# DeltaNet stage: gate cumulative sums for later batches formed from GpSimd-prepared operands in the `mt` slots and one wide matmul

A Trainium2 kernel in raw Bass, reviewed for correctness before it was run.

## The reference

~~~python
import math
import jax
import jax.numpy as jnp
from jax import lax
import numpy as np
D_MODEL = 1024
BATCH = 1
SEQ = 512
DEPTH = 1
MIX_WIDTH = D_MODEL // 2
DN_HEADS = 4
DN_DIM = MIX_WIDTH // DN_HEADS
DN_CONV = 5
CHUNK = 64
POOL_WINDOWS = (2, 4, 8, 16)
POOL_GROUPS = 4
POOL_DIM = MIX_WIDTH // POOL_GROUPS
ML_HEADS = 4
ML_V_DIM = MIX_WIDTH // ML_HEADS
ML_QK_DIM = ML_V_DIM // 2
N_BRANCH = 3
N_EXPERTS = 32
N_GROUPS = 8
EXPERTS_PER_GROUP = N_EXPERTS // N_GROUPS
TOP_K = 2
D_EXPERT = D_MODEL // 2
MOE_BLOCK = 128
LN_EPS = 1e-5
NORM_EPS = 1e-6
SPLITS = (3 * MIX_WIDTH,
          MIX_WIDTH,
          2 * DN_HEADS,
          2 * DN_HEADS,
          MIX_WIDTH,
          ML_HEADS * ML_QK_DIM,
          ML_HEADS * ML_QK_DIM,
          MIX_WIDTH,
          MIX_WIDTH,
          2 * ML_HEADS,
          2 * ML_HEADS,
          N_BRANCH * D_MODEL)
D_IN_PROJ = sum(SPLITS)
kernel_name = 'hybrid_gdn_pool_mlstm_grouped_moe_encoder'
def layer_norm(x, g, b):
    xf = x.astype(jnp.float32)
    mu = jnp.mean(xf, -1, keepdims=True)
    var = jnp.mean(jnp.square(xf - mu), -1, keepdims=True)
    return ((xf - mu) * lax.rsqrt(var + LN_EPS) * g.astype(jnp.float32) + b.astype(jnp.float32)).astype(x.dtype)
def head_rms_norm(h, w):
    h = h * lax.rsqrt(jnp.mean(h * h, -1, keepdims=True) + NORM_EPS)
    return h.reshape(h.shape[0], h.shape[1], -1) * w
def head_layer_norm(h, w):
    h = h - jnp.mean(h, -1, keepdims=True)
    h = h * lax.rsqrt(jnp.mean(h * h, -1, keepdims=True) + NORM_EPS)
    return h.reshape(h.shape[0], h.shape[1], -1) * w
def l2norm(x):
    return x * lax.rsqrt(jnp.sum(x * x, -1, keepdims=True) + NORM_EPS)
def centred_depthwise_conv(x, w):
    width, ch = w.shape
    pad = width // 2
    return lax.conv_general_dilated(x, w[:, None, :], window_strides=(1,), padding=[(pad, pad)],
                                    dimension_numbers=('NWC', 'WIO', 'NWC'), feature_group_count=ch)
def tri_masks(n):
    ones = jnp.ones((n, n), dtype=bool)
    return jnp.tril(ones), jnp.tril(ones, -1)
def gated_delta_rule(q, k, v, beta, g):
    nb, nh, ns, dk = q.shape
    dv = v.shape[-1]
    nc = ns // CHUNK
    q, k, v = (t.reshape(nb, nh, nc, CHUNK, -1) for t in (q, k, v))
    beta, g = (t.reshape(nb, nh, nc, CHUNK) for t in (beta, g))
    incl, strict = tri_masks(CHUNK)
    gc = jnp.cumsum(g, axis=-1)
    decay = jnp.exp(jnp.where(incl, gc[..., :, None] - gc[..., None, :], -jnp.inf))
    kb = k * beta[..., None]
    m = jnp.where(strict, jnp.einsum('bhnid,bhnjd->bhnij', kb, k) * decay, 0.0)
    a_mat = m + jnp.eye(CHUNK, dtype=m.dtype)
    rhs = jnp.concatenate([v * beta[..., None], kb * jnp.exp(gc)[..., None]], axis=-1)
    sol = lax.linalg.triangular_solve(a_mat, rhs, left_side=True, lower=True, unit_diagonal=True)
    u, w = sol[..., :dv], sol[..., dv:]
    g_last = gc[..., -1]
    k_dec = k * jnp.exp(g_last[..., None] - gc)[..., None]
    def step(state, inp):
        w_n, u_n, kd_n, gl_n = inp
        v_new = u_n - jnp.einsum('bhlk,bhkv->bhlv', w_n, state)
        state_next = state * jnp.exp(gl_n)[..., None, None] + jnp.einsum('bhlk,bhlv->bhkv', kd_n, v_new)
        return state_next, (state, v_new)
    xs = tuple(jnp.moveaxis(t, 2, 0) for t in (w, u, k_dec, g_last))
    s0 = jnp.zeros((nb, nh, dk, dv), jnp.float32)
    _, (states, v_new) = lax.scan(step, s0, xs)
    states = jnp.moveaxis(states, 0, 2)
    v_new = jnp.moveaxis(v_new, 0, 2)
    attn = jnp.einsum('bhnid,bhnjd->bhnij', q, k) * decay
    o = (jnp.einsum('bhnld,bhndv->bhnlv', q * jnp.exp(gc)[..., None], states)
         + jnp.einsum('bhnij,bhnjv->bhniv', attn, v_new))
    return o.reshape(nb, nh, ns, dv)
def mlstm_chunkwise(q, k, v, i_pre, f_pre):
    nb, nh, ns, dqk = q.shape
    dv = v.shape[-1]
    nc = ns // CHUNK
    q, k, v = (t.reshape(nb, nh, nc, CHUNK, -1) for t in (q, k, v))
    i_pre, f_pre = (t.reshape(nb, nh, nc, CHUNK) for t in (i_pre, f_pre))
    incl, _ = tri_masks(CHUNK)
    bc = jnp.cumsum(jax.nn.log_sigmoid(f_pre), axis=-1)
    b_last = bc[..., -1]
    d_log = jnp.where(incl, bc[..., :, None] - bc[..., None, :] + i_pre[..., None, :], -jnp.inf)
    lw = b_last[..., None] - bc + i_pre
    a_max = jnp.max(lw, -1)
    wgt = jnp.exp(lw - a_max[..., None])
    c_chunk = jnp.einsum('bhnl,bhnld,bhnle->bhnde', wgt, k, v)
    n_chunk = jnp.einsum('bhnl,bhnld->bhnd', wgt, k)
    def step(carry, inp):
        c, nv, m = carry
        cc, ncv, am, bl = inp
        m_new = jnp.maximum(bl + m, am)
        sp = jnp.exp(bl + m - m_new)
        sc = jnp.exp(am - m_new)
        c_new = c * sp[..., None, None] + cc * sc[..., None, None]
        n_new = nv * sp[..., None] + ncv * sc[..., None]
        return (c_new, n_new, m_new), (c, nv, m)
    init = (jnp.zeros((nb, nh, dqk, dv), jnp.float32), jnp.zeros((nb, nh, dqk), jnp.float32),
            jnp.zeros((nb, nh), jnp.float32))
    xs = tuple(jnp.moveaxis(t, 2, 0) for t in (c_chunk, n_chunk, a_max, b_last))
    _, (c_prev, n_prev, m_prev) = lax.scan(step, init, xs)
    c_prev, n_prev, m_prev = (jnp.moveaxis(t, 0, 2) for t in (c_prev, n_prev, m_prev))
    inter_log = bc + m_prev[..., None]
    m_out = jnp.maximum(inter_log, jnp.max(d_log, -1))
    s = jnp.einsum('bhnid,bhnjd->bhnij', q, k) * jnp.exp(d_log - m_out[..., None])
    inter = jnp.exp(inter_log - m_out)
    num = (inter[..., None] * jnp.einsum('bhnld,bhnde->bhnle', q, c_prev)
           + jnp.einsum('bhnij,bhnje->bhnie', s, v))
    den = inter * jnp.einsum('bhnld,bhnd->bhnl', q, n_prev) + jnp.sum(s, -1)
    h = num / jnp.maximum(jnp.abs(den), jnp.exp(-m_out))[..., None]
    return h.reshape(nb, nh, ns, dv)
def bidirectional(fn, shared, fwd_gates, bwd_gates):
    flip = lambda t: jnp.flip(t, axis=2)
    y_f = fn(*shared, *fwd_gates)
    y_b = fn(*[flip(t) for t in shared], *[flip(t) for t in bwd_gates])
    return y_f + flip(y_b)
def multiscale_pool(u, w_group, scale):
    nb, ns, _ = u.shape
    cs = jnp.concatenate([jnp.zeros((nb, 1, MIX_WIDTH), u.dtype), jnp.cumsum(u, axis=1)], axis=1)
    pos = jnp.arange(ns)
    outs = []
    for gi, win in enumerate(POOL_WINDOWS):
        lo = jnp.clip(pos - win // 2, 0, ns)
        hi = jnp.clip(pos + win // 2, 0, ns)
        cg = cs[:, :, gi * POOL_DIM:(gi + 1) * POOL_DIM]
        mean = (cg[:, hi] - cg[:, lo]) / (hi - lo).astype(u.dtype)[None, :, None]
        outs.append(mean - u[:, :, gi * POOL_DIM:(gi + 1) * POOL_DIM])
    p = jnp.stack(outs, axis=2)
    y = jnp.einsum('bsgc,gcd->bsgd', p, w_group).reshape(nb, ns, MIX_WIDTH)
    return y * scale
def hybrid_mixer(h, w_in, dn_conv_w, dn_a_log, dn_dt_bias, dn_norm_w, pool_w, pool_scale,
                 ml_gate_b, ml_norm_w, w_branch, w_out):
    nb, ns, _ = h.shape
    f32 = jnp.float32
    idx = [int(c) for c in np.cumsum(SPLITS)[:-1]]
    proj = h @ w_in
    (dn_qkv, dn_z, dn_a, dn_b, pool_u, ml_q, ml_k, ml_v, ml_o, ml_i, ml_f,
     gate_pre) = jnp.split(proj, idx, axis=-1)
    heads = lambda t, nh: t.astype(f32).reshape(nb, ns, nh, -1).transpose(0, 2, 1, 3)
    dir_gates = lambda t: t.astype(f32).reshape(nb, ns, 2, -1).transpose(2, 0, 3, 1)
    qkv = jax.nn.silu(centred_depthwise_conv(dn_qkv.astype(f32), dn_conv_w.astype(f32)))
    dq, dk, dv = jnp.split(qkv, 3, axis=-1)
    dq = l2norm(heads(dq, DN_HEADS)) * DN_DIM ** -0.5
    dk = l2norm(heads(dk, DN_HEADS))
    dv = heads(dv, DN_HEADS)
    beta = jax.nn.sigmoid(dir_gates(dn_b))
    a_log = dn_a_log.astype(f32).reshape(2, 1, DN_HEADS, 1)
    dt_bias = dn_dt_bias.astype(f32).reshape(2, 1, DN_HEADS, 1)
    g = -jnp.exp(a_log) * jax.nn.softplus(dir_gates(dn_a) + dt_bias)
    o_dn = bidirectional(gated_delta_rule, (dq, dk, dv), (beta[0], g[0]), (beta[1], g[1]))
    y_dn = head_rms_norm(o_dn.transpose(0, 2, 1, 3), dn_norm_w.astype(f32)) * jax.nn.silu(dn_z.astype(f32))
    y_pool = multiscale_pool(pool_u.astype(f32), pool_w.astype(f32), pool_scale.astype(f32))
    mq = heads(ml_q, ML_HEADS)
    mk = heads(ml_k, ML_HEADS) * ML_QK_DIM ** -0.5
    mv = heads(ml_v, ML_HEADS)
    gb = ml_gate_b.astype(f32).reshape(2, 2, 1, ML_HEADS, 1)
    ig = dir_gates(ml_i) + gb[0]
    fg = dir_gates(ml_f) + gb[1]
    h_ml = bidirectional(mlstm_chunkwise, (mq, mk, mv), (ig[0], fg[0]), (ig[1], fg[1]))
    y_ml = head_layer_norm(h_ml.transpose(0, 2, 1, 3), ml_norm_w.astype(f32)) * jax.nn.sigmoid(ml_o.astype(f32))
    branches = jnp.stack([y_dn, y_pool, y_ml], axis=2).astype(h.dtype)
    y = jnp.einsum('bsrm,rmd->bsrd', branches, w_branch)
    gate = jax.nn.sigmoid(gate_pre.reshape(nb, ns, N_BRANCH, D_MODEL))
    merged = jnp.sum(gate * y, axis=2)
    return merged @ w_out
def route(h2, router_w, router_b):
    t = h2.shape[0]
    scores = jax.nn.sigmoid(h2.astype(jnp.float32) @ router_w.astype(jnp.float32))
    sel = (scores + router_b.astype(jnp.float32)).reshape(t, N_GROUPS, EXPERTS_PER_GROUP)
    group_score = jnp.sum(lax.top_k(sel, TOP_K)[0], axis=-1)
    grp = jnp.argmax(group_score, axis=-1)
    sel_in = sel[jnp.arange(t), grp]
    _, local = lax.top_k(sel_in, TOP_K)
    expert = grp[:, None] * EXPERTS_PER_GROUP + local
    w = jnp.take_along_axis(scores, expert, axis=1)
    return expert, w / jnp.sum(w, axis=-1, keepdims=True)
def moe_ffn(h, router_w, router_b, w1, w3, w2):
    nb, ns, d = h.shape
    t = nb * ns
    h2 = h.reshape(t, d)
    expert, gate = route(h2, router_w, router_b)
    a = t * TOP_K
    flat_e = expert.reshape(a)
    flat_tok = jnp.repeat(jnp.arange(t, dtype=jnp.int32), TOP_K)
    flat_w = gate.reshape(a)
    order = jnp.argsort(flat_e)
    e_sorted = flat_e[order]
    counts = jnp.bincount(flat_e, length=N_EXPERTS)
    padded = ((counts + MOE_BLOCK - 1) // MOE_BLOCK) * MOE_BLOCK
    start = jnp.cumsum(counts) - counts
    pend = jnp.cumsum(padded)
    pstart = pend - padded
    dest = pstart[e_sorted] + jnp.arange(a) - start[e_sorted]
    n_rows = a + N_EXPERTS * MOE_BLOCK
    n_blocks = n_rows // MOE_BLOCK
    row_tok = jnp.full((n_rows,), t, dtype=jnp.int32).at[dest].set(flat_tok[order])
    row_w = jnp.zeros((n_rows,), jnp.float32).at[dest].set(flat_w[order])
    block_expert = jnp.clip(jnp.searchsorted(pend, jnp.arange(n_blocks) * MOE_BLOCK, side='right'),
                            0, N_EXPERTS - 1)
    hp = jnp.concatenate([h2, jnp.zeros((1, d), h2.dtype)], axis=0)
    xb = hp[row_tok].reshape(n_blocks, MOE_BLOCK, d)
    def expert_block(args):
        xblk, e = args
        act = jax.nn.silu(xblk @ w1[e]) * (xblk @ w3[e])
        return act @ w2[e]
    yb = lax.map(expert_block, (xb, block_expert))
    y = yb.reshape(n_rows, d).astype(jnp.float32) * row_w[:, None]
    out = jnp.zeros((t + 1, d), jnp.float32).at[row_tok].add(y)[:t]
    return out.reshape(nb, ns, d).astype(h.dtype)
def setup_inputs(seed: int = 0) -> dict:
    key = jax.random.key(seed)
    ks = jax.random.split(key, 24)
    f32 = jnp.float32
    nrm = lambda i, shape, scale: jax.random.normal(ks[i], shape, f32) * scale
    out_scale = (8.0 * DEPTH) ** -0.25
    dt = jnp.exp(jax.random.uniform(ks[4], (DEPTH, 2 * DN_HEADS), f32, math.log(1e-3), math.log(1e-1)))
    dn_dt_bias = dt + jnp.log(-jnp.expm1(-dt))
    dn_a_log = jnp.log(jax.random.uniform(ks[5], (DEPTH, 2 * DN_HEADS), f32, 1.0, 16.0))
    f_bias = jnp.tile(jnp.linspace(3.0, 6.0, ML_HEADS, dtype=f32), (DEPTH, 2)) + nrm(6, (DEPTH, 2 * ML_HEADS), 0.1)
    i_bias = nrm(7, (DEPTH, 2 * ML_HEADS), 0.1)
    return {
        'x': nrm(0, (BATCH, SEQ, D_MODEL), 1.0),
        'ln_in_g': 1.0 + nrm(1, (D_MODEL,), 0.02),
        'ln_in_b': nrm(2, (D_MODEL,), 0.02),
        'w_in': nrm(3, (DEPTH, D_MODEL, D_IN_PROJ), D_MODEL ** -0.5),
        'dn_conv_w': nrm(8, (DEPTH, DN_CONV, 3 * MIX_WIDTH), DN_CONV ** -0.5),
        'dn_a_log': dn_a_log,
        'dn_dt_bias': dn_dt_bias,
        'dn_norm_w': 1.0 + nrm(9, (DEPTH, MIX_WIDTH), 0.02),
        'pool_w': nrm(10, (DEPTH, POOL_GROUPS, POOL_DIM, POOL_DIM), POOL_DIM ** -0.5),
        'pool_scale': 1.0 + nrm(11, (DEPTH, MIX_WIDTH), 0.02),
        'ml_gate_b': jnp.concatenate([i_bias, f_bias], axis=-1),
        'ml_norm_w': 1.0 + nrm(12, (DEPTH, MIX_WIDTH), 0.02),
        'w_branch': nrm(13, (DEPTH, N_BRANCH, MIX_WIDTH, D_MODEL), MIX_WIDTH ** -0.5),
        'w_out': nrm(14, (DEPTH, D_MODEL, D_MODEL), out_scale * D_MODEL ** -0.5),
        'ln_mix_g': 1.0 + nrm(15, (DEPTH, D_MODEL), 0.02),
        'ln_mix_b': nrm(16, (DEPTH, D_MODEL), 0.02),
        'router_w': nrm(17, (D_MODEL, N_EXPERTS), D_MODEL ** -0.5),
        'router_b': nrm(18, (N_EXPERTS,), 0.01),
        'moe_w1': nrm(19, (DEPTH, N_EXPERTS, D_MODEL, D_EXPERT), D_MODEL ** -0.5),
        'moe_w3': nrm(20, (DEPTH, N_EXPERTS, D_MODEL, D_EXPERT), D_MODEL ** -0.5),
        'moe_w2': nrm(21, (DEPTH, N_EXPERTS, D_EXPERT, D_MODEL), out_scale * D_EXPERT ** -0.5),
        'ln_ffn_g': 1.0 + nrm(22, (DEPTH, D_MODEL), 0.02),
        'ln_ffn_b': nrm(23, (DEPTH, D_MODEL), 0.02),
    }
def reference(x, ln_in_g, ln_in_b, w_in, dn_conv_w, dn_a_log, dn_dt_bias, dn_norm_w, pool_w, pool_scale,
              ml_gate_b, ml_norm_w, w_branch, w_out, ln_mix_g, ln_mix_b, router_w, router_b,
              moe_w1, moe_w3, moe_w2, ln_ffn_g, ln_ffn_b):
    alpha = (2.0 * DEPTH) ** 0.25
    h = layer_norm(x, ln_in_g, ln_in_b)
    for l in range(DEPTH):
        mix = hybrid_mixer(h, w_in[l], dn_conv_w[l], dn_a_log[l], dn_dt_bias[l], dn_norm_w[l],
                           pool_w[l], pool_scale[l], ml_gate_b[l], ml_norm_w[l], w_branch[l], w_out[l])
        h = layer_norm(alpha * h + mix, ln_mix_g[l], ln_mix_b[l])
        ffn = moe_ffn(h, router_w, router_b, moe_w1[l], moe_w3[l], moe_w2[l])
        h = layer_norm(alpha * h + ffn, ln_ffn_g[l], ln_ffn_b[l])
    return h
_drawn_inputs = setup_inputs
def setup_inputs(seed=0):
    import zlib
    import numpy as np
    out = dict(_drawn_inputs(seed))
    spreads = {}
    factors = {'dn_norm_w': 10.508,
     'pool_scale': 3.681,
     'ml_norm_w': 15.839,
     'ln_ffn_g': 8.012,
     'ln_ffn_b': 8.225}
    for name, (base, spread) in spreads.items():
        noise = np.random.default_rng([zlib.crc32(name.encode()), seed]).standard_normal(out[name].shape)
        drawn = base * np.exp(spread * noise) if base else spread * noise
        out[name] = jnp.asarray(drawn.astype(out[name].dtype))
    for name, factor in factors.items():
        out[name] = (out[name] * factor).astype(out[name].dtype)
    return out
~~~

## The kernel before

This version passed the check below.

Parts that the change does not touch are left out, as marked.

~~~python
import concourse.bass as bass
from concourse import mybir
from concourse.alu_op_type import AluOpType as ALU
from contextlib import ExitStack
import numpy as np
F32 = mybir.dt.float32
F32R = mybir.dt.float32r
I32 = mybir.dt.int32
ACT = mybir.ActivationFunctionType
AX = mybir.AxisListType
P = 128
SEQ, DM = 512, 1024
NT = SEQ // P
KT = DM // P
MW = DM // 2
NH = 4
DV = MW // NH
QK = DV // 2
TAPS = 5
LN_EPS, NORM_EPS = 1e-5, 1e-6
ALPHA = 2.0 ** 0.25
NE, NG = 32, 8
EPG = NE // NG
FE = DM // 2
SLOTS = 64
WC = KT * FE
HALF = WC // 2
NRAW, NSPLIT = 12, 3
OVER = (2 * SEQ) // SLOTS
FAR = 4096
TE_COLS = NT * NE + 6 * NT
NEG = -1.0e30
OFF = np.cumsum([0, 3 * MW, MW, 2 * NH, 2 * NH, MW, NH * QK, NH * QK, MW, MW, 2 * NH, 2 * NH, 3 * DM])
C_Q, C_K, C_V, C_Z, C_A, C_U, C_MQ, C_MV, C_MO, C_I, C_G = (
    0, MW, 2 * MW, int(OFF[1]), int(OFF[2]), int(OFF[4]), int(OFF[5]), int(OFF[7]), int(OFF[8]), int(OFF[9]), int(OFF[11]))
BASE = 8
LEVELS = [8, 16, 32, 64]
NL = len(LEVELS)
def constants():
# ... lines 40 to 43 left out
    cols["down"] = np.tile(np.arange(NG, 0, -1.0), (P, 1))
    cols["place"] = np.tile(np.arange(4.0), (P, 1))
    cols["count"] = np.tile(np.arange(float(SLOTS)), (P, 1))
    cols["steps"] = np.tile(SLOTS * np.arange(1.0, SEQ // SLOTS), (P, 1))
# ... lines 48 to 68 left out
CONST = constants()
COFF, NCONST = {}, 0
# ... lines 71 to 73 left out
PRODUCTS = ((0, 0), (0, 1), (1, 0))
# ... lines 75 to 91 left out
SM_CONV, SM_NORM, SM_W, SM_BIAS, SM_RB, SM_RW = 0, 60, 72, 328, 360, 392
SM_COLS = 392 + KT * NE
def hybrid_encoder(nc, x, ln_in_g, ln_in_b, w_in, pool_w, w_branch, w_out, ln_mix_g, ln_mix_b,
# ... lines 95 to 97 left out
    def sem(name):
        stages[-1].append(nc.alloc_semaphore(name))
# ... lines 100 to 109 left out
    def next_stage():
        if len(stages) > 1:
            for s in stages[-2]:
                nc.release_semaphore(s)
        stages.append([])
    kept_out, next_bw = [nc.alloc_semaphore(f"kept_out{i}") for i in range(2)], nc.alloc_semaphore("next_bw")
    h2_dram = nc.dram_tensor("h2_dram", (SEQ, DM), F32, kind="Internal").ap()
    h_dram = nc.dram_tensor("h_dram", (SEQ, DM), F32, kind="Internal").ap()
    kept_dram = nc.dram_tensor("kept_dram", (2, KT, P, SEQ), F32, kind="Internal").ap()
    y_dram = nc.dram_tensor("y_dram", (2 * SEQ, DM), F32, kind="Internal").ap()
    mrow_dram = nc.dram_tensor("mrow_dram", (2, NH, SEQ), F32, kind="Internal").ap()
    with root:
        def sb(stack, name, shape, dt=F32, side=None):
            return stack.enter_context(nc.sbuf_tensor(name, shape, dt, side=side))
        def pb(stack, name, shape=(P, 512), dt=F32):
            return stack.enter_context(nc.psum_tensor(name, list(shape), dt))
# ... lines 126 to 171 left out
def front(nc, sem, sb, pb, cn, v):
# ... lines 173 to 179 left out
    with st:
# ... lines 181 to 230 left out
        W = 256
        starts = [at + W * i for at in (C_Q, C_K, C_V, C_MQ, C_MV, C_U, C_MO, C_Z) for i in range(2)]
        NCH = len(starts)
        ROWS_OUT = 12
# ... lines 235 to 242 left out
        NQKV = 12
        with nc.Block() as block:
            @block.sync
            def _(sp_):
# ... lines 247 to 252 left out
                for c, at in enumerate(starts):
                    if c == 2:
                        sp_.dma_start(lng, v["ln_in_g"].to_broadcast([P, DM])).then_inc(row_in, 16)
                        sp_.dma_start(lnb, v["ln_in_b"].to_broadcast([P, DM])).then_inc(row_in, 16)
                        sp_.dma_start(sml[:, :], small).then_inc(small_in, 16)
                        sp_.dma_start(cst[:, P:NCONST], const[:, P:]).then_inc(const_in, 16)
# ... lines 259 to 273 left out
            def _(pe):
# ... lines 275 to 350 left out
                def head_sum(m):
                    pe.wait_ge(square_done, m + 1)
                    if m >= 2:
                        pe.wait_ge(root_done, m - 1)
                    pe.matmul(tp[m % 2][:, :], ones, sq[:, m % 2, :], start=True, stop=True).then_inc(sum_done, 1)
                def token_rows(m):
                    t = m % 4
# ... lines 358 to 367 left out
                def pool_mix(g):
                    pe.wait_ge(pooled, g + 1)
                    if g >= 2:
                        pe.wait_ge(pool_done, g - 1)
                    pe.matmul(rps[g % 2][:, :], pw[:, g, :], yT[:, 1, g, :], start=True, stop=True).then_inc(pool_mixed, 1)
                chunk_pair(4, head_sum)
                pe.wait_ge(scan_done, 2)
# ... lines 375 to 521 left out
            def _(dve):
# ... lines 523 to 569 left out
                def gates():
# ... lines 571 to 585 left out
                    chain.link(dve.tensor_tensor(sp[:, 2, :, 0:8], sp[:, 2, :, 0:8], bc(bias[:, 0:8], 1, NT), ALU.mult))
                    dve.tensor_scalar(gg[:, :, 0:8], sp[:, 2, :, 0:8], -1.0, None, ALU.mult).then_inc(gates_done, 1)
                    dve.tensor_tensor(gg[:, :, 8:16], sp[:, 2, :, 8:16], sp[:, 1, :, 8:16], ALU.subtract).then_inc(gates_done, 1)
                    dve.wait_ge(gates_done, 2)
                    dve.memset(others[:, 0, 0:4], 0.0)
# ... lines 591 to 621 left out
                dve.wait_ge(cum_copied, 1)
                dve.tensor_tensor(acol[:, :, :], gg[:, :, 16:24], cum[:, :, 16:24], ALU.subtract).then_inc(a_done, 1)
                dve.wait_ge(row_in, 32)
                dve.wait_ge(turned, 2 * NT)
# ... lines 626 to 678 left out
def mlstm(nc, sem, sb, pb, cn, v):
# ... lines 680 to 682 left out
    MX = 3
    with st:
# ... lines 685 to 702 left out
        Z_STEPS = KT * len(PRODUCTS)
# ... lines 704 to 711 left out
        with nc.Block() as block:
# ... lines 713 to 726 left out
            def _(pe):
                def score(h, count):
                    for j in range(NT):
# ... lines 730 to 734 left out
                        pe.matmul(qb[n % 2][:, :], v["mk"][:, h // 2, j * P:(j + 1) * P], mq[:, h, :],
                                  start=True, stop=True).then_inc(score_done, 1)
                def numerator(n):
                    h, d = n // 2, n % 2
# ... lines 739 to 910 left out
def deltanet(nc, sem, sb, pb, cn, v):
    sml, epsc, yT, qkT, kTok, vTok, beta, cum, gg = (
        v[k] for k in ("sml", "epsc", "yT", "qkT", "kTok", "vTok", "beta", "cum", "gg"))
    ident, ones = v["ident"], v["ones"]
    st = ExitStack()
    NB = 2 * NT
    BATCH = [(m % 2, m // 2 if m % 2 == 0 else NT - 1 - m // 2) for m in range(NB)]
    with st:
        def four(name, n):
            return sb(st, name, [P, n, NH, P])
        mt, tt, tn, at, qe = (four(name, 4) for name in ("mt", "tt", "tn", "at", "qe"))
        ot, rhs = four("ot", 2), four("rhs", 2)
        DIR_B, DIR_T = NH * BASE * BASE + BASE * BASE, NH * BASE + BASE
        own, prod, inv = carve(v["cst"][:, NCONST:], 2 * NH * BASE, 2 * NH * BASE, 3 * DIR_T)
        own, prod = (r.rearrange("p (d h j) -> p d h j", d=2, h=NH) for r in (own, prod))
        facts = sb(st, "facts", [P, 2 * DIR_B + 4 * BASE * BASE - BASE])
        wide = facts[:, 0:2 * NH * BASE * BASE].rearrange("p (g k j) -> p g k j", k=BASE, j=BASE)
        y1s = four("y1s", 2)
        stage = v["h2"][:, 3, :].rearrange("p (a s) -> p a s", a=2)
        sig = sb(st, "sigd", [P, SEQ])
        gw, bw = v["gw"], v["bw"]
        w_rows, w_branch = v["w_rows"], v["w_branch"]
        h_part = v["h_part"]
        gws = sb(st, "gws", [P, 2, 2, KT, P], F32R)
        gw_part = [[gws[:, r, i, :, :] for i in range(2)] for r in range(2)]
        vn, vnd = rhs, four("vnd", 2)
        state = four("state", 2)
        oT = sb(st, "oT", [P, NH, SEQ])
        eg = sb(st, "eg", [P, NT, 3, 8])
        ncum = sml[:, SM_W:SM_W + NT * 8].rearrange("p (t n) -> p t n", t=NT)
        root_col = sml[:, SM_W + NT * 8:SM_W + NT * 8 + NT * NH].rearrange("p (t h) -> p t h", t=NT)
        pr = [pb(st, f"pr{i}") for i in range(2)]
        lv = [pb(st, f"lv{i}") for i in range(2)]
        fill_ps = [pb(st, f"fill_ps{i}") for i in range(2)]
        sc = [pb(st, f"sc{i}") for i in range(2)]
        (gr_done, kk_done, qk_done, turn_done, dif_ready, dec_ready, egr_ready, qe_ready, kk_used, mt_ready, tt_ready,
         at_ready, tn_copied) = (sem("dn_" + n) for n in (
             "gr_done", "kk_done", "qk_done", "turn_done", "dif_ready", "dec_ready", "egr_ready", "qe_ready", "kk_used",
             "mt_ready", "tt_ready", "at_ready", "tn_copied"))
        ot_ready, y1_done, y1_copied, p2_done, t_updated, again_done, again_copied = (
            sem("dn_" + n) for n in ("ot_ready", "y1_done", "y1_copied", "p2_done", "t_updated", "again_done", "again_copied"))
        ks_done, r_ready, tr_done, vn_ready, ds_done, o_done, s_updated, o_taken = (
            sem("dn_" + n) for n in ("ks_done", "r_ready", "tr_done", "vn_ready", "ds_done", "o_done", "s_updated", "o_taken"))
        eg_arg, eg_ready, s_zero = sem("dn_eg_arg"), sem("dn_eg_ready"), sem("dn_s_zero")
        osq_done, osum_done, oroot_done, orec_done, ospread_done, ospread_used, y_done = (
            sem("dn_" + n) for n in ("osq", "osum", "oroot", "orec", "ospread", "ospread_used", "y"))
        ncum_done = sem("dn_ncum")
        dve_chain, y1_cleared = sem("dn_dve_chain"), sem("dn_y1_cleared")
        masked, spread, base_done, base_copied = (sem("dn_" + n) for n in ("masked", "spread", "base_done", "base_copied"))
        gw_in, bw_in = [sem(f"dn_gw_in{i}") for i in range(2)], [sem(f"dn_bw_in{i}") for i in range(2)]
        gate_done, branch_done, sig_done, gated, kept_done = (
            sem("dn_" + n) for n in ("gate_done", "branch_done", "sig_done", "gated", "kept_done"))
        gw_high, gw_low = sem("dn_gw_high"), sem("dn_gw_low")
        kept_out, next_bw = v["kept_out"], v["next_bw"]
        order = []
        for m in range(2):
            order += [("gram", m), ("attn", m)]
        order += [("spread", 0), ("base", 0), ("solve_base", 0), ("turn", 0), ("turn", 1)]
        for p in range(NT):
            a, b = 2 * p, 2 * p + 1
            for l in range(NL):
                order += [("y1", a, l), ("y1", b, l)]
                if p >= 1 and l <= 1:
                    order += [(("read", "write")[l], m) for m in (a - 2, b - 2)]
                if p + 1 < NT:
                    order += {1: [("gram", a + 2)], 2: [("gram", b + 2)], 3: [("base", p + 1)]}.get(l, [])
                order += [("p2", a, l), ("p2", b, l)]
                if p >= 1 and l == 0:
                    order += [("solve", a - 2), ("solve", b - 2)]
                if l < NL - 1:
                    order += [("again", a, l), ("again", b, l)]
                if p + 1 < NT:
                    order += {1: [("attn", a + 2)], 2: [("attn", b + 2), ("spread", p + 1)]}.get(l, [])
                if l == 3:
                    order += [("norm", m) for m in (a - 2, b - 2) if m >= NB // 2]
                    if p + 1 < NT:
                        order += [("solve_base", p + 1), ("turn", a + 2), ("turn", b + 2)]
                    order += [("root", m) for m in (a - 2, b - 2) if m >= NB // 2]
        for step in ("read", "solve", "write"):
            order += [(step, NB - 2), (step, NB - 1)]
        order += [("norm", NB - 2), ("norm", NB - 1), ("root", NB - 2), ("root", NB - 1)]
        fill = []
        for c in range(KT):
            for what, r, n in (("gate", 1, KT), ("branch", 1, NH), ("gate", 2, KT), ("branch", 2, NH), ("gate", 0, KT)):
                fill += [("fill", what, c, r, k) for k in range(n)]
        weight = {"gram": 2.2, "attn": 1.2, "turn": 1.0, "spread": 0.0, "base": 1.0, "solve_base": 3.0, "y1": 0.8, "p2": 1.0, "again": 0.7,
                  "read": 0.5, "solve": 0.5, "write": 0.2, "norm": 1.5, "root": 1.5}
        slot = lambda op: weight[op[0]] if op[1] % 2 == 1 or op[0] not in ("y1", "p2", "again", "read", "solve", "write") else 0.0
        whole = sum(slot(op) for op in order)
        mixed, given, seen = [], 0, 0.0
        for op in order:
            mixed.append(op)
            seen += slot(op)
            upto = min(len(fill), int(len(fill) * seen / whole + 0.5))
            mixed += fill[given:upto]
            given = upto
        order = mixed
        def at_level(m, l):
            return (m // 2) * 2 * NL + 2 * l + m % 2
        def at_again(m, l):
            return (m // 2) * 2 * (NL - 1) + 2 * l + m % 2
        def tile(t):
            return slice(t * P, (t + 1) * P)
        def heads(ap):
# ... lines 1015 to 1037 left out
        with nc.Block() as block:
            @block.sync
            def _(sp):
# ... lines 1041 to 1057 left out
                for c in range(KT):
                    for i in range(3):
                        load_gate(3 * c + i)
                        if i < 2:
                            load_branch(2 * c + i)
                        if i == 1 and c >= 1:
                            keep(sp, c - 1)
                for k in range(NH - 1):
# ... lines 1066 to 1069 left out
                    sp.dma_start(v["h2"][:, k, :], w_branch[0][k * P:(k + 1) * P, :]).then_inc(next_bw, 16)
                keep(sp, KT - 1)
            @block.tensor
            def _(pe):
                pe.wait_ge(s_zero, 2)
                for op in order:
                    if op[0] == "fill":
                        what, c, r, k = op[1:]
                        if what == "gate":
                            g = fill_gate(c, r)
                            if k == 0:
                                pe.wait_ge(gw_low, g + 1)
                                wait_bank(pe, what, c, r)
                            for a, b in PRODUCTS:
                                last = pe.matmul(fill_bank(what, c, r)[:, :], gw_part[g % 2][a][:, k, :], h_part[b][:, k, :],
                                                 start=(k == 0 and a + b == 0), stop=(k == KT - 1 and a == 1))
                            if k == KT - 1:
                                last.then_inc(gate_done, 1)
                        else:
                            b = fill_branch(c, r)
                            if k == 0:
                                pe.wait_ge(bw_in[b % 2], 16 * (b // 2 + 1))
                                wait_bank(pe, what, c, r)
                            last = pe.matmul(fill_bank(what, c, r)[:, :], bw[b % 2][:, k, :], yT[:, r, k, :], start=(k == 0), stop=(k == NH - 1))
                            if k == NH - 1:
                                last.then_inc(branch_done, 1)
                        continue
                    kind, m = op[0], op[1]
                    d, t = BATCH[m]
                    tri = cn("upto" if d == 0 else "after")
                    if kind == "gram":
                        if m >= 1:
                            pe.wait_ge(at_ready, m)
                            pe.wait_ge(kk_used, m)
                        if m % 2 == 0 and m >= 2:
                            pe.wait_ge(tn_copied, m)
                        for h in range(NH):
                            last = pe.matmul(pr[0][:, tile(h)], gg[:, t, 4 * d + h:4 * d + h + 1].to_broadcast([P, P]), tri,
                                             start=True, stop=True)
                        last.then_inc(gr_done, 1)
                        for h in range(NH):
                            last = pe.matmul(pr[1][:, tile(h)], qkT[:, 1, h, tile(t)], qkT[:, 1, h, tile(t)],
                                             start=True, stop=True)
                        last.then_inc(kk_done, 1)
                    elif kind == "attn":
                        pe.wait_ge(dif_ready, m + 1)
                        pe.wait_ge(egr_ready, m + 1)
                        for h in range(NH):
                            last = pe.matmul(pr[0][:, tile(h)], qkT[:, 1, h, tile(t)], qkT[:, 0, h, tile(t)],
                                             start=True, stop=True)
                        last.then_inc(qk_done, 1)
                    elif kind == "base":
                        pe.wait_ge(spread, m + 1)
                        pe.matmul(pr[1][:, :], cn("block"), facts[:, 0:2 * NH * BASE * BASE],
                                  start=True, stop=True).then_inc(base_done, 1)
                    elif kind == "turn":
                        pe.wait_ge(tt_ready, m + 1)
                        if m % 2 == 1:
                            pe.wait_ge(tn_copied, m)
                        for h in range(NH):
                            last = pe.transpose(pr[1][:, tile(h)], tt[:, m % 4, h, :], ident)
                        last.then_inc(turn_done, 1)
                    elif kind == "y1":
                        l = op[2]
                        i = at_level(m, l)
                        pe.wait_ge(ot_ready, i + 1)
                        pe.wait_ge(tn_copied, m + 1)
                        if i >= 2:
                            pe.wait_ge(t_updated, i - 1)
                        if l > 0:
                            pe.wait_ge(again_copied, at_again(m, l - 1) + 1)
                        for h in range(NH):
                            last = pe.matmul(packed(lv[d], 0, l)[:, h], ot[:, i % 2, h, :],
                                             halves(tn[:, m % 4, :, :], l, d)[:, h], start=True, stop=True)
                        last.then_inc(y1_done, 1)
                    elif kind == "p2":
                        l = op[2]
                        pe.wait_ge(y1_copied, at_level(m, l) + 1)
                        pe.wait_ge(y1_cleared, at_level(m, l) + 1)
                        for h in range(NH):
                            last = pe.matmul(packed(lv[d], 1, l)[:, h], y1s[:, d, h, :],
                                             halves(tt[:, m % 4, :, :], l, 1 - d)[:, h], start=True, stop=True)
                        last.then_inc(p2_done, 1)
                    elif kind == "again":
                        l = op[2]
                        pe.wait_ge(t_updated, at_level(m, l) + 1)
                        for h in range(NH):
                            last = pe.transpose(lv[d][:, tile(h)], tt[:, m % 4, h, :], ident)
                        last.then_inc(again_done, 1)
                    elif kind == "norm":
                        n = m - NB // 2
                        pe.wait_ge(osq_done, n + 1)
                        pe.wait_ge(o_taken, m + 1)
                        if m < NB - 2:
                            pe.wait_ge(s_updated, m + 1)
                        for h in range(NH):
                            last = pe.matmul(sc[m % 2][:, h:h + 1], mt[:, m % 4, h, :], ones[:, 0:1], start=True, stop=True)
                        last.then_inc(osum_done, 1)
                    elif kind == "root":
                        n = m - NB // 2
                        pe.wait_ge(orec_done, n + 1)
                        for h in range(NH):
                            last = pe.matmul(sc[m % 2][:, tile(h)], root_col[:, n, h:h + 1].to_broadcast([P, P]), ident,
                                             start=True, stop=True)
                        last.then_inc(ospread_done, 1)
                    elif kind == "read":
                        if m >= 2:
                            pe.wait_ge(s_updated, m - 1)
                        if m >= NB // 2 + 2:
                            pe.wait_ge(ospread_used, m - NB // 2 - 1)
                        for h in range(NH):
                            last = pe.matmul(sc[m % 2][:, tile(h)], qkT[:, 1, h, tile(t)], state[:, d, h, :],
# ... lines 1182 to 1203 left out
            def _(act):
# ... lines 1205 to 1215 left out
                for op in order:
# ... lines 1217 to 1236 left out
                    if kind == "gram":
                        act.wait_ge(gr_done, m + 1)
                        if m >= 4:
                            act.wait_ge(o_done, m - 3)
                        act.activation(qe[:, m % 4, :, :], heads(pr[0]), ACT.Exp).then_inc(egr_ready, 1)
                        act.wait_ge(dif_ready, m + 1)
                        act.wait_ge(ncum_done, 1)
                        for h in range(NH):
                            last = act.activation(at[:, m % 4, h, :], at[:, m % 4, h, :], ACT.Exp, bias=ncum[:, t, 4 * d + h:4 * d + h + 1])
                        last.then_inc(dec_ready, 1)
                    elif kind == "base":
# ... lines 1248 to 1250 left out
                        act.activation(facts[:, 0:2 * DIR_B].rearrange("p (d x) -> p d x", d=2)[:, :, 0:NH * BASE * BASE],
                                       pr[1][:, :].rearrange("p (d x) -> p d x", d=2), ACT.Copy).then_inc(base_copied, 1)
                    elif kind == "turn":
                        act.wait_ge(turn_done, m + 1)
                        act.activation(tn[:, m % 4, :, :], heads(pr[1]), ACT.Copy).then_inc(tn_copied, 1)
                    elif kind == "again":
                        l = op[2]
# ... lines 1258 to 1264 left out
                    elif kind == "write" and m < NB // 2:
                        act.wait_ge(o_done, m + 1)
                        act.activation(oT[:, :, tile(t)], heads(sc[m % 2]), ACT.Copy).then_inc(o_taken, 1)
                    elif kind == "norm":
                        n = m - NB // 2
                        act.wait_ge(o_taken, m + 1)
                        if n >= 1:
                            act.wait_ge(osum_done, n)
                        act.activation(mt[:, m % 4, :, :], oT[:, :, tile(t)], ACT.Square).then_inc(osq_done, 1)
                        act.wait_ge(osum_done, n + 1)
                        act.activation(root_col[:, n, :], sc[m % 2][:, 0:NH], ACT.Sqrt,
                                       scale=1.0 / DV, bias=epsc[:, 2:3]).then_inc(oroot_done, 1)
            @block.vector
            def _(dve):
                chain = Chain(dve, dve_chain)
                for d in range(2):
                    dve.memset(state[:, d, :, :], 0.0).then_inc(s_zero, 1)
                dve.tensor_scalar(ncum[:, :, :], cum[:, :, 0:8], -1.0, None, ALU.mult).then_inc(ncum_done, 1)
                chain.add(dve.tensor_copy(eg[:, :, 0, :], cum[:, :, 0:8]))
                chain.add(dve.tensor_tensor(eg[:, :, 1, :], cum[:, :, 8:16], cum[:, :, 0:8], ALU.subtract))
# ... lines 1285 to 1295 left out
                for op in order:
# ... lines 1297 to 1318 left out
                    if kind == "gram":
# ... lines 1320 to 1322 left out
                        dd = at[:, m % 4, :, :]
                        dve.tensor_tensor(dd, heads(pr[0]), bc(cn("neg_fwd" if d == 0 else "neg_bwd"), 1, NH), ALU.add).then_inc(dif_ready, 1)
                        dve.wait_ge(kk_done, m + 1)
                        dve.wait_ge(dec_ready, m + 1)
                        if m >= 4:
                            dve.wait_ge(ot_ready, at_level(m - 4, NL - 1) + 1)
                            dve.wait_ge(tr_done, m - 3)
                        dve.tensor_tensor(mt[:, m % 4, :, :], heads(pr[1]), dd, ALU.mult).then_inc(kk_used, 1)
                        dve.wait_ge(kk_used, m + 1)
                        dve.tensor_tensor(mt[:, m % 4, :, :], mt[:, m % 4, :, :], bc(beta[:, t, col], 2, P), ALU.mult).then_inc(mt_ready, 1)
                    elif kind == "spread":
                        for i in range(2):
# ... lines 1335 to 1341 left out
                        chain.link(dve.tensor_copy(inv[:, 0:2 * DIR_T].rearrange("p (d x) -> p d x", d=2)[:, :, 0:NH * BASE]
                                                   .rearrange("p d (h j) -> p d h j", h=NH), bc(bc(cn("within"), 1, 2), 2, NH)))
                    elif kind == "solve_base":
                        dve.wait_ge(base_copied, m + 1)
                        for s in range(BASE - 1):
# ... lines 1347 to 1349 left out
                            row = dirs(facts, k * BASE, DIR_B + s * BASE + s + 1, n, BASE * BASE)
                            chain.link(dve.tensor_tensor(prod[:, :, :, 0:n], column.to_broadcast([P, 2, NH, n]), row, ALU.mult))
                            chain.link(dve.tensor_tensor(rest, rest, prod[:, :, :, 0:n], ALU.subtract))
                        for i in range(2):
                            n = 2 * m + i
                            dve.tensor_tensor(tt[:, n % 4, :, :].rearrange("p h (b j) -> p h b j", j=BASE),
                                              bc(inv[:, (1 - i) * DIR_T:(1 - i) * DIR_T + NH * BASE].rearrange("p (h j) -> p h j", h=NH), 2, P // BASE),
                                              bc(cn("block").rearrange("p (b j) -> p b j", j=BASE), 1, NH), ALU.mult).then_inc(tt_ready, 1)
                    elif kind == "attn":
                        dve.wait_ge(qk_done, m + 1)
                        if m >= 4:
                            dve.wait_ge(o_done, m - 3)
                        dve.tensor_tensor(at[:, m % 4, :, :], heads(pr[0]), at[:, m % 4, :, :], ALU.mult).then_inc(at_ready, 1)
                    elif kind == "p2":
                        l = op[2]
                        dve.wait_ge(p2_done, at_level(m, l) + 1)
                        old = halves(tt[:, m % 4, :, :], l, 1 - d)
                        dve.tensor_tensor(old, old, packed(lv[d], 1, l), ALU.subtract).then_inc(t_updated, 1)
                    elif kind == "read":
                        dve.wait_ge(ks_done, m + 1)
                        dve.wait_ge(eg_ready, 1)
                        r = rhs[:, d, :, :]
                        chain.link(dve.tensor_tensor(r, heads(sc[m % 2]), bc(eg[:, t, 0, col], 2, DV), ALU.mult))
                        dve.tensor_tensor(r, vTok[:, t, :, :], r, ALU.subtract).then_inc(r_ready, 1)
                    elif kind == "solve":
                        dve.wait_ge(tr_done, m + 1)
                        chain.link(dve.tensor_tensor(vn[:, d, :, :], heads(sc[m % 2]), bc(beta[:, t, col], 2, DV), ALU.mult))
                        if m >= 2:
                            dve.wait_ge(ds_done, m - 1)
                        dve.tensor_tensor(vnd[:, d, :, :], vn[:, d, :, :], bc(eg[:, t, 1, col], 2, DV), ALU.mult).then_inc(vn_ready, 1)
                    elif kind == "write":
                        dve.wait_ge(o_done, m + 1)
                        if m >= NB // 2:
                            dve.tensor_tensor(oT[:, :, tile(t)], oT[:, :, tile(t)], heads(sc[m % 2]), ALU.add).then_inc(o_taken, 1)
                        if m < NB - 2:
                            s = state[:, d, :, :]
                            chain.link(dve.tensor_tensor(s, s, bc(eg[:, t, 2, col], 2, DV), ALU.mult))
                            dve.wait_ge(ds_done, m + 1)
                            dve.tensor_tensor(s, s, heads(sc[m % 2]), ALU.add).then_inc(s_updated, 1)
                    elif kind == "norm":
                        n = m - NB // 2
                        dve.wait_ge(oroot_done, n + 1)
                        dve.reciprocal(root_col[:, n, :], root_col[:, n, :]).then_inc(orec_done, 1)
                    elif kind == "root":
                        n = m - NB // 2
                        r, o = tn[:, m % 4, :, :], oT[:, :, tile(t)]
                        dve.wait_ge(o_taken, m + 1)
                        dve.wait_ge(ospread_done, n + 1)
                        dve.tensor_tensor(r, heads(sc[m % 2]), o, ALU.mult).then_inc(ospread_used, 1)
                        dve.wait_ge(ospread_used, n + 1)
                        dve.tensor_tensor(yT[:, 0, :, tile(t)], yT[:, 0, :, tile(t)], r, ALU.mult).then_inc(y_done, 1)
            @block.gpsimd
            def _(pool):
                v["zero_last"](pool)
                for op in order:
                    if op[0] == "fill":
                        continue
                    kind, m = op[0], op[1]
                    d, t = BATCH[m]
                    if kind == "gram":
                        pool.wait_ge(egr_ready, m + 1)
                        pool.tensor_tensor(qe[:, m % 4, :, :], qe[:, m % 4, :, :], qkT[:, 0, :, tile(t)], ALU.mult).then_inc(qe_ready, 1)
                    elif kind == "attn":
                        pool.wait_ge(mt_ready, m + 1)
                        pool.tensor_tensor(tt[:, m % 4, :, :], mt[:, m % 4, :, :], bc(cn("block"), 1, NH), ALU.mult).then_inc(masked, 1)
                    elif kind == "y1":
                        l = op[2]
                        i = at_level(m, l)
                        if i >= 2:
                            pool.wait_ge(p2_done, i - 1)
                        pool.memset(y1s[:, d, :, :], 0.0).then_inc(y1_cleared, 1)
                        pool.wait_ge(mt_ready, m + 1)
                        if i >= 2:
                            pool.wait_ge(y1_done, i - 1)
                        pool.tensor_tensor(ot[:, i % 2, :, :], mt[:, m % 4, :, :], bc(cn(f"level{d}_{LEVELS[l]}"), 1, NH),
                                           ALU.mult).then_inc(ot_ready, 1)
def weight_units(count):
    units = []
    for e in range(count + 1):
        if e < count:
            units += [("w1", e, 0), ("w1", e, 1), ("w3", e, 0), ("w3", e, 1)]
        if e >= 1:
            units += [("w2", e - 1, 0), ("w2", e - 1, 1)]
    return units
def carve(room, *sizes):
    views, at = [], 0
    for n in sizes:
        views.append(room[:, at:at + n])
        at += n
    return views
def back(nc, sem, sb, pb, cn, v):
    w_in, w_branch, w_out = v["w_in"], v["w_branch"], v["w_out"]
    cst, sml, epsc, yT, h2 = (v[k] for k in ("cst", "sml", "epsc", "yT", "h2"))
    ident, ones = v["ident"], v["ones"]
    raw = v["wraw"]
    dram = {name: v["moe_" + name].rearrange("e (p k) n -> e p (k n)", p=P) for name in ("w1", "w3", "w2")}
    FT = FE // P
    TE = NT * NE
    st = ExitStack()
    with st:
# ... lines 1450 to 1473 left out
        merged = raw[:, 6:8, :].rearrange("p a (b n) -> p (a b) n", n=SEQ)
        free_at = COFF["upto"][0]
        lng, lnb = cst[:, free_at:free_at + DM], cst[:, free_at + DM:free_at + 2 * DM]
        sco, posk, sk = carve(cst[:, free_at + 2 * DM:free_at + 2 * DM + TE_COLS], TE, 2 * NT, 4 * NT)
# ... lines 1478 to 1515 left out
        AT_ROWS = TE + NE
        AT_SPARE = AT_ROWS + 2 * NE
        AT_SUMS = AT_SPARE + 2 * OVER
# ... lines 1519 to 1538 left out
        S = Signals()
# ... lines 1540 to 1768 left out
        with nc.Block() as block:
            @block.sync
            def _(sp):
# ... lines 1772 to 1776 left out
                for c in range(KT):
# ... lines 1778 to 1782 left out
                    sp.dma_start(wo[:, half, :, :], w_out.rearrange("(k p) n -> p k n", p=P)[:, :, half * 512:half * 512 + 512]).then_inc(wo_in[half], 16)
                sp.dma_start(lng, v["ln_mix_g"].to_broadcast([P, DM])).then_inc(ln_in, 16)
                sp.dma_start(lnb, v["ln_mix_b"].to_broadcast([P, DM])).then_inc(ln_in, 16)
                first_weights(sp, range(2))
                sp.wait_ge(branch_done, KT)
# ... lines 1788 to 1798 left out
                def between(q):
                    if q == 6 * 8:
                        sp.wait_ge(over_ready, 1)
                        sp.dma_start(gf, v["ln_ffn_g"].to_broadcast([P, DM])).then_inc(lnf_in, 16)
                        sp.dma_start(bf, v["ln_ffn_b"].to_broadcast([P, DM])).then_inc(lnf_in, 16)
                sync_program(sp, S, NE, lambda eng, w, e: w[e], NRAW, between)
                left = blocks_left(sp)
# ... lines 1806 to 1817 left out
            def _(pe):
# ... lines 1819 to 1827 left out
                pe.wait_ge(col_scaled, 1)
                pe.matmul(cp[:, AT_SUMS:AT_SUMS + 2 * NE], ones, sums, start=True, stop=True).then_inc(col_summed, 1)
                def project(t, half, ks=range(KT)):
                    n = 2 * t + half
# ... lines 1832 to 1842 left out
                    if k == KT - 1:
                        last.then_inc(out_done, 1)
                def turn(t):
                    pe.wait_ge(res_done, 2 * t + 2)
                    for half in range(2):
# ... lines 1848 to 1880 left out
                pe.matmul(cp[:, 0:TE], ones, earlier[:, 0:NT, :].rearrange("p t e -> p (t e)"), start=False, stop=True)
                pe.matmul(cp[:, TE:TE + NE], ones, earlier[:, NT, :], start=True, stop=True).then_inc(pos_done, 1)
                pe.wait_ge(table_done, 1)
                for i in range(2 * NT):
# ... lines 1885 to 2175 left out
def kernel(**inputs):
# ... lines 2177 to 2200 left out
    for name, t in arrays.items():
# ... lines 2202 to 2205 left out
        args.append(nc.dram_tensor(f"in_{name}", t.shape, _mybir.dt.from_np(t.dtype), kind="ExternalInput").ap())
    args.append(nc.dram_tensor("result", (SEQ, DM), _mybir.dt.float32, kind="ExternalOutput").ap())
# ... lines 2208 to 2211 left out
~~~

## The change

The row-broadcast cumulative gate of each batch was built by four 128-column matmuls, each loading a broadcast gate column as its stationary operand. From batch 2 on, GpSimd now multiplies the gate column by the triangle for all four heads ahead of time, into the batch's own still unused `mt` slot. TensorE then needs a single 512-column matmul against the constant `ones`. The new semaphore `gr_laid` hands the slot from GpSimd to TensorE.

~~~diff
--- before.py
+++ after.py
@@ -953,9 +953,9 @@
             sem("dn_" + n) for n in ("ks_done", "r_ready", "tr_done", "vn_ready", "ds_done", "o_done", "s_updated", "o_taken"))
         eg_arg, eg_ready, s_zero = sem("dn_eg_arg"), sem("dn_eg_ready"), sem("dn_s_zero")
         osq_done, osum_done, oroot_done, orec_done, ospread_done, ospread_used, y_done = (
             sem("dn_" + n) for n in ("osq", "osum", "oroot", "orec", "ospread", "ospread_used", "y"))
-        ncum_done = sem("dn_ncum")
+        ncum_done, gr_laid = sem("dn_ncum"), sem("dn_gr_laid")
         dve_chain, y1_cleared = sem("dn_dve_chain"), sem("dn_y1_cleared")
         masked, spread, base_done, base_copied = (sem("dn_" + n) for n in ("masked", "spread", "base_done", "base_copied"))
         gw_in, bw_in = [sem(f"dn_gw_in{i}") for i in range(2)], [sem(f"dn_bw_in{i}") for i in range(2)]
         gate_done, branch_done, sig_done, gated, kept_done = (
@@ -1102,11 +1102,15 @@
                             pe.wait_ge(at_ready, m)
                             pe.wait_ge(kk_used, m)
                         if m % 2 == 0 and m >= 2:
                             pe.wait_ge(tn_copied, m)
-                        for h in range(NH):
-                            last = pe.matmul(pr[0][:, tile(h)], gg[:, t, 4 * d + h:4 * d + h + 1].to_broadcast([P, P]), tri,
-                                             start=True, stop=True)
+                        if m >= 2:
+                            pe.wait_ge(gr_laid, m - 1)
+                            last = pe.matmul(pr[0][:, :], ones, mt[:, m % 4, :, :].rearrange("p h s -> p (h s)"), start=True, stop=True)
+                        else:
+                            for h in range(NH):
+                                last = pe.matmul(pr[0][:, tile(h)], gg[:, t, 4 * d + h:4 * d + h + 1].to_broadcast([P, P]), tri,
+                                                 start=True, stop=True)
                         last.then_inc(gr_done, 1)
                         for h in range(NH):
                             last = pe.matmul(pr[1][:, tile(h)], qkT[:, 1, h, tile(t)], qkT[:, 1, h, tile(t)],
                                              start=True, stop=True)
@@ -1408,8 +1412,13 @@
                     d, t = BATCH[m]
                     if kind == "gram":
                         pool.wait_ge(egr_ready, m + 1)
                         pool.tensor_tensor(qe[:, m % 4, :, :], qe[:, m % 4, :, :], qkT[:, 0, :, tile(t)], ALU.mult).then_inc(qe_ready, 1)
+                    elif kind == "turn" and m + 2 < NB:
+                        nd, nt = BATCH[m + 2]
+                        tri = cn("upto" if nd == 0 else "after")
+                        pool.tensor_tensor(mt[:, (m + 2) % 4, :, :], bc(gg[:, nt, 4 * nd:4 * nd + NH], 2, P), bc(tri, 1, NH),
+                                           ALU.mult).then_inc(gr_laid, 1)
                     elif kind == "attn":
                         pool.wait_ge(mt_ready, m + 1)
                         pool.tensor_tensor(tt[:, m % 4, :, :], mt[:, m % 4, :, :], bc(cn("block"), 1, NH), ALU.mult).then_inc(masked, 1)
                     elif kind == "y1":
~~~

## The check

The check is the build for the chip, then a run in the instruction-level simulator with its race detector on. The run must end, and the outputs must be finite and agree with the reference within bounds. The ways it can end:

A. it passes
B. a data race: two accesses to the same memory (SBUF, PSUM or DRAM) that nothing orders, a PSUM bank conflict among them
C. a semaphore race: a wait that different increments can meet, or an increment or clear that is not ordered with a wait and can change what the wait sees
D. deadlock or hang: instructions wait on each other for ever, whether the build finds the cycle, the simulator stops, or the run times out
E. NaN or inf turns up in an output or on the way
F. wrong values: finite, but they differ from the reference by more than the check allows
G. a read of memory that was never written or still holds another tile's data, or an access out of bounds
H. the build refuses the kernel: no space, an operand or instruction that the hardware rules do not allow, or a check of the builder such as low-precision accumulation
I. the chip stops the program with an error

## The review, before the run

**Algebra and shapes.** The old product was out[i,j] = Σk gg[k,h]·tri[k,j], with `gg` broadcast as the stationary operand. The new one is Σk 1·(gg[k,h]·tri[k,j]), which is the same sum. The triangle holds 0/1, so GpSimd's product is exact. `bc(gg[:, nt, 4 * nd:4 * nd + NH], 2, P)` has the form of the existing `bc(beta[:, t, col], 2, P)`. `bc(tri, 1, NH)` matches `bc(cn("block"), 1, NH)`. The rearranged `mt` slice is a contiguous [128, 512], and the output fills one 2 KiB bank. `ones` already serves as a full stationary operand in `head_sum`. Direction and token block come from `BATCH[m + 2]`, so they belong to the batch that will use them.

**Counts.** `turn` occurs once per batch, in order 0..7, so `m + 2 < NB` gives six increments, for batches 2..7. Batch m's data is increment number m-1, and TensorE waits `gr_laid, m - 1`. Batch 2 waits for 1 and batch 7 for 6. Only GpSimd increments it, in program order.

**Deadlock.** Batches 2 and 3 are laid at turns 0 and 1, before the pair loop. Their grams come at p=0, levels 1 and 2. Batch 4 is laid at turn 2, at the end of p=0, and read at p=1 level 1. Batch 6 is laid at the end of p=1 and read in p=2. The lay is always earlier in the shared `order`, and the new GpSimd branch itself waits on nothing.

**Slot reuse of `mt`.** This deserves the most care. Laying batch n overwrites slot n%4, last used by batch n-4.
- DVE wrote that slot for n-4. GpSimd has already passed `mt_ready` for that batch.
- TensorE's gram read of the slot for n-4 precedes DVE's write through `gr_done`/`kk_done`, hence precedes that `mt_ready`.
- The remaining visible readers of n-4 are GpSimd's own `attn` mask and its `ot` products. The last is `y1` at level 3, earlier in GpSimd's stream. At p=0, `y1(0,3)` and `y1(1,3)` both precede turn 2, which writes slot 0.
- ACT's `norm` squares also use `mt`, but only for batches 4..7, starting at p=3. The last lay is at turn 5, in p=1.

**After the lay.** DVE writes `mt` for batch n only after `dve.wait_ge(kk_done, m + 1)`. The Gram matmul carrying that increment follows the `ones` matmul on TensorE, so the laid data has been consumed. DVE's old guard for m ≥ 4 (`ot_ready`, `tr_done`) remains. GpSimd's next read of the slot waits on `mt_ready`.

**Least trusted place.** The lay has no wait against GpSimd's own level-3 read of the same slot. That read is `ot[:, i % 2, :, :]` from `mt[:, m % 4, :, :]`, and the intervening waits do not reach its completion: for i=7, `y1_done` ≥ 6 covers only i=5. This is a write after read on one in-order engine. Each Q7 core handles the same 16 partitions in both instructions. The Trainium skill's GPSIMD Engine Reference describes the danger as reading partitions that another core wrote in the preceding instruction, which does not apply here. Only a detector that demands a semaphore for same-engine write after read would object.

**PSUM.** `pr[0]` is still guarded by `at_ready, m`, and `pr[1]` by `kk_used` and `tn_copied`. One `start=True` matmul replaces four in disjoint columns, with no accumulation across them.

**Other points.** `gg` and the triangles come from an earlier stage and are not rewritten here, so nothing uninitialised is read. GpSimd touches only SBUF. Rounding can differ at most at fp32 level. One more semaphore is a small allocation risk.

Chances: A 78, B 12, C 1, D 2, E 1, F 2, G 1, H 2, I 1.

Forecast: A.

## The result

The version failed with a data race.

~~~text
RaceCondition: Single-core race (core 0)
WRITE(mt) without proper synchronization with prior op READ(mt) which is Pool instruction #59, but this WRITE is only synchronized with Pool instructions through #55.
Prior Instruction I-5378 :  PL TensorTensor wait:S[dn_y1_done]>=5 out=[dt.float32@ot_set:[[1024, 128], [1, 512]]] in=[dt.float32@mt_set:[[2048, 128], [1, 512]], dt.float32@cst_set+1515:[[2683, 128], [0, 4], [1, 128]]] op=AluOpType.mult  update:S[dn_ot_ready]++1
Current Instruction I-5384 :  PL TensorTensor out=[dt.float32@mt_set:[[2048, 128], [1, 512]]] in=[dt.float32@gg_set+48:[[96, 128], [1, 4], [0, 128]], dt.float32@cst_set+483:[[2683, 128], [0, 4], [1, 128]]] op=AluOpType.mult  update:S[dn_gr_laid]++1
~~~

## The repair

A later version passed the same check. Against the failing version:

~~~diff
--- before.py
+++ after.py
@@ -1409,18 +1409,20 @@
                     if op[0] == "fill":
                         continue
                     kind, m = op[0], op[1]
                     d, t = BATCH[m]
                     if kind == "gram":
                         pool.wait_ge(egr_ready, m + 1)
                         pool.tensor_tensor(qe[:, m % 4, :, :], qe[:, m % 4, :, :], qkT[:, 0, :, tile(t)], ALU.mult).then_inc(qe_ready, 1)
                     elif kind == "turn" and m + 2 < NB:
                         nd, nt = BATCH[m + 2]
+                        if m >= 2:
+                            pool.wait_ge(ot_ready, at_level(m - 2, NL - 1) + 1)
                         tri = cn("upto" if nd == 0 else "after")
                         pool.tensor_tensor(mt[:, (m + 2) % 4, :, :], bc(gg[:, nt, 4 * nd:4 * nd + NH], 2, P), bc(tri, 1, NH),
                                            ALU.mult).then_inc(gr_laid, 1)
                     elif kind == "attn":
                         pool.wait_ge(mt_ready, m + 1)
                         pool.tensor_tensor(tt[:, m % 4, :, :], mt[:, m % 4, :, :], bc(cn("block"), 1, NH), ALU.mult).then_inc(masked, 1)
                     elif kind == "y1":
                         l = op[2]
                         i = at_level(m, l)
~~~

## Why

**The two instructions.** Both accesses in the message are GpSimd instructions on slot 0 of `mt`.

The prior read carries `wait:S[dn_y1_done]>=5`. In the `y1` branch that wait is `pool.wait_ge(y1_done, i - 1)`, so i = 6. `at_level(0, 3)` = 0 + 6 + 0 = 6, so this is batch 0 at the last level. It forms `ot[:, i % 2, :, :]` from `mt[:, m % 4, :, :]`.

The current write is the new line under `kind == "turn"`. Its input is `gg_set+48` with a row of 96 = 4 blocks of 24 columns, so it reads block 2, column 0: t = 2, d = 0. That is `BATCH[4]`, the lay issued at turn 2. `(2 + 2) % 4` = 0, the same slot.

**Why nothing orders them.** The write has no wait of its own, so only GpSimd's earlier waits can help. After the i = 6 product, GpSimd runs the memset and the product of `y1(1, 3)`, i = 7. These wait for `p2_done` ≥ 6 and `y1_done` ≥ 6. Six `y1_done` increments cover i = 0..5. TensorE's `y1` for i = 5 waited for `ot_ready` ≥ 6, which vouches for GpSimd's products only through i = 5.

The message's gap of four agrees. From the i = 5 product, with waits not counted, GpSimd issues gram 3, attn 3, the memset of `y1(0, 3)`, then the i = 6 product. If the latter is #59, the i = 5 product is #55, the last instruction the detector counts as synchronized. Position in the GpSimd stream alone is not accepted as order.

**How the change created it.** Before, the first write of a reused slot was DVE's Gram product, guarded by `dve.wait_ge(ot_ready, at_level(m - 4, NL - 1) + 1)` and `dve.wait_ge(tr_done, m - 3)`. The change put an earlier writer, on another engine, in front of that guard and gave it none. The lays at turns 0 and 1 fill slots 2 and 3 for the first time and have no earlier reader in this stage. The lays at turns 3, 4 and 5 have the same gap by the code, but the message names only the first.

**The repair.** One wait removes the fault: `pool.wait_ge(ot_ready, at_level(m - 2, NL - 1) + 1)`, under `if m >= 2`. The outgoing batch is (m + 2) − 4 = m − 2, and its last `mt` read is at level `NL - 1`. For m = 2 the wait is for 7, the increment of the i = 6 product. For m = 3, 4, 5 it is for 8, 15 and 16. This is the `ot_ready` part of the old DVE guard, restated for the new first writer. The `tr_done` part was not carried over, and the version that passed shows that the check does not ask for it. Taking `tr_done` to come from TensorE's left-out `solve`, it would even have hung: at turn 2 GpSimd would wait for batch 0's `solve`, which TensorE reaches only after `y1` of batch 2, and that `y1` needs an `ot_ready` increment that GpSimd makes after turn 2. It cannot deadlock, because GpSimd itself makes those increments earlier in its stream.

The wait is real: the write cannot start until the read has completed. It is more than a silencing of the detector, though whether the chip needs it is a separate matter (below).

**What has nothing to do with it.** The `ones` matmul, the count `pe.wait_ge(gr_laid, m - 1)`, the choice of direction and block, and the `gr_laid` allocation are unchanged in the version that passed.

**Not settled.** No comparison of the failing version's values with the reference is shown. The lines of TensorE's `solve` are left out, but the repaired version passed with the detector on, so no further unordered access was found there.

## On a chip

Probably only the checker objects, though no chip run is shown. The Trainium skill's GPSIMD Engine Reference says each core serves its own 16 partitions of every instruction and starts the next only after finishing its share; both instructions here use the same partitions of `mt`, so the read should finish first on each core. The danger that page reports is a read of partitions written by a different core, which this is not.

## The review in hindsight

The review found the exact pair and did the decisive arithmetic: "for i=7, `y1_done` ≥ 6 covers only i=5". That is what the detector later reported. It then chose A and left B at 12.

Its sentences "This is a write after read on one in-order engine" and "Only a detector that demands a semaphore for same-engine write after read would object." are not refuted by the run. What went wrong is the weight given to the second: it was assumed without evidence that this detector would not object. The check was stated to run with a race detector, so an argument about the chip's cores did not answer the question asked.

The code gave a warning. DVE waits on its own semaphores in many places, for example `dve.wait_ge(kk_used, m + 1)` and `dve.wait_ge(ospread_used, n + 1)`, so program order on one engine is not generally relied on. Those are read-after-write cases. In the visible GpSimd loop of the passing version, no slot was overwritten by GpSimd on the strength of its own program order: rewrites of `ot` and `y1s` wait for `y1_done` and `p2_done`. The new lay was the first there to do so, so that loop gave no ground for trusting it.

The checks of algebra, counts and deadlock were right.

## What to carry to other kernels

When a change adds an earlier writer to a reused buffer, go through every guard that stood before the old first writer and carry over those that order accesses to that buffer, even if the new writer runs on the same engine as the last reader. A guard that protects something else may not belong there: moved to an earlier point it can wait on work that comes later. For each reuse, work out which increment vouches for each engine's last access and whether the writer's waits reach that number. The detector here does not accept GpSimd program order between a read and a later overwrite; a wait on the reader's own semaphore does satisfy it. Keep "is it safe on the chip" and "does the check accept it" as separate questions.
